# A change to a kernel

A Trainium2 kernel in Tile for eight cores. Each change is traced through the code before it is run; then its result is given, and at the end why.

## The inputs

From the reference program:

~~~python
D_MODEL = 1024
BATCH = 1
SEQ = 512
DEPTH = 2
EXPAND = 2
D_INNER = EXPAND * D_MODEL
HEAD_DIM = 64
ROPE_THETA = 500000.0
ROPE_DIM = HEAD_DIM // 4
BLOCK = 128
EPS = 1e-6
DA_WIDTH = D_INNER // 2
DA_VDIM = 2 * HEAD_DIM
DA_HEADS = DA_WIDTH // DA_VDIM
HG_WIDTH = D_INNER - DA_WIDTH
HG_EXPAND = 128
HG_HEADS = HG_WIDTH // HG_EXPAND
HG_CHUNK = 64
SW_HEADS = D_INNER // HEAD_DIM
SW_KV_HEADS = SW_HEADS // 8
SW_WINDOW = 128
N_EVEN = (DEPTH + 1) // 2
N_ODD = DEPTH // 2
EVEN_SIZES = (DA_WIDTH, DA_WIDTH, DA_WIDTH, DA_WIDTH,
              HG_WIDTH, HG_WIDTH, HG_WIDTH, HG_WIDTH, HG_WIDTH)
ODD_SIZES = (D_INNER, SW_KV_HEADS * HEAD_DIM, SW_KV_HEADS * HEAD_DIM, D_INNER)
EVEN_IN = sum(EVEN_SIZES)
ODD_IN = sum(ODD_SIZES)
kernel_name = "hybrid_diffattn_hgrn2_swa_encoder"
_drawn_inputs = setup_float32
def setup_float32(seed: int = 0) -> dict:
    key = jax.random.key(0)
    ks = jax.random.split(key, 16)
    f32 = jnp.float32
    nrm = lambda k, shp, sc: jax.random.normal(k, shp, f32) * sc
    return {
        "x": nrm(ks[0], (BATCH, SEQ, D_MODEL), 1.0),
        "norm_even": 1.0 + nrm(ks[1], (N_EVEN, D_MODEL), 0.02),
        "w_in_even": nrm(ks[2], (N_EVEN, D_MODEL, EVEN_IN), D_MODEL ** -0.5),
        "lambda_qk": nrm(ks[3], (N_EVEN, 4, HEAD_DIM), 0.1),
        "subln_w": 1.0 + nrm(ks[4], (N_EVEN, DA_VDIM), 0.02),
        "hgrn_norm_w": 1.0 + nrm(ks[5], (N_EVEN, HG_EXPAND), 0.02),
        "hgrn_lb_logits": nrm(ks[6], (2, N_EVEN, HG_WIDTH), 0.5),
        "w_out_even": nrm(ks[7], (N_EVEN, D_INNER, D_MODEL), D_INNER ** -0.5),
        "norm_odd": 1.0 + nrm(ks[8], (N_ODD, D_MODEL), 0.02),
        "w_in_odd": nrm(ks[9], (N_ODD, D_MODEL, ODD_IN), D_MODEL ** -0.5),
        "sink_logits": nrm(ks[10], (N_ODD, SW_HEADS), 0.5),
        "w_out_odd": nrm(ks[11], (N_ODD, D_INNER, D_MODEL), D_INNER ** -0.5),
        "final_norm": 1.0 + nrm(ks[12], (D_MODEL,), 0.02),
    }
def setup_float32(seed=0):
    import zlib
    import numpy as np
    out = dict(_drawn_inputs(seed))
    spreads = {}
    factors = {'norm_even': 3.165,
     'lambda_qk': 8.0,
     'subln_w': 8.0,
     'hgrn_norm_w': 6.455,
     'norm_odd': 8.0,
     'sink_logits': 8.0,
     'final_norm': 2.893}
    for name, (base, spread) in spreads.items():
        noise = np.random.default_rng([zlib.crc32(name.encode()), seed]).standard_normal(out[name].shape)
        drawn = base * np.exp(spread * noise) if base else spread * noise
        out[name] = __import__('jax').numpy.asarray(drawn.astype(out[name].dtype))
    for name, factor in factors.items():
        out[name] = (out[name] * factor).astype(out[name].dtype)
    return out
def setup_inputs():
    return {k: jnp.asarray(v).astype(jnp.bfloat16) for k, v in setup_float32(0).items()}
~~~

## The kernel

This version passes the check below. Parts that the changes do not touch are left out, as marked.

~~~python
import numpy as np
import ml_dtypes
from concourse import mybir
import concourse.bass as bass
from concourse.kernels.custom_comms.mesh import tile_mesh_alltoall_device
RG = [list(range(8))]
BF = mybir.dt.bfloat16
FH = mybir.dt.float16
F32 = mybir.dt.float32
U8 = mybir.dt.uint8
I32 = mybir.dt.int32
ENG = {mybir.EngineType.PE, mybir.EngineType.Activation, mybir.EngineType.DVE, mybir.EngineType.Pool}
# ... lines 13 to 15 left out
EPS = 1e-6
LAM_INIT = 0.2
HLEV = (1, 2, 4, 8, 16, 32, 64)
def input_shard_spec():
    return {"w_out_even": (None, None, "hbm"), "w_out_odd": (None, None, "hbm"),
# ... lines 21 to 35 stand in the diff
    m_next = np.where(f <= p, 0.0, -1e30)
    inv = 500000.0 ** (-np.arange(0, 16, 2, dtype=np.float32) / 16.0)
# ... lines 38 to 49 stand in the diff
    return cb, ch, np.concatenate(masks, axis=1)
def kernel(tc, ins, outs):
    nc = tc.nc
    cb_np, ch_np, mk_np = _consts()
    cb_d = nc.inline_tensor(cb_np, name="cbf")
    ch_d = nc.inline_tensor(ch_np, name="chf")
    mk_d = nc.inline_tensor(mk_np, name="hgmask")
    x, w1, wo1, w2, wo2 = ins["x"], ins["w_in_even"], ins["w_out_even"], ins["w_in_odd"], ins["w_out_odd"]
    V, A, G, T = nc.vector, nc.scalar, nc.gpsimd, nc.tensor
    dma = nc.sync.dma_start
# ... lines 60 to 73 stand in the diff
        half = pid % 2
        def wload(dst, src, c0, n):
            dma(out=dst, in_=src[0, :, bass.ds(c0, n)].rearrange("(k p) c -> p k c", p=128))
        w_f = sb.tile([128, 8, 128], BF, name="w_f")
        w_b = sb.tile([128, 8, 128], BF, name="w_b")
        w_q = sb.tile([128, 8, 128], BF, name="w_q")
        w_v = sb.tile([128, 8, 256], BF, name="w_v")
        w_qa = sb.tile([128, 8, 128], BF, name="w_qa")
        w_ka = sb.tile([128, 8, 128], BF, name="w_ka")
        w_g = sb.tile([128, 8, 256], BF, name="w_g")
        wload(w_q[:], w1, off + 4 * 1024, 128)
        wload(w_f[:], w1, off + 5 * 1024, 128)
        wload(w_b[:], w1, off + 6 * 1024, 128)
        mk = sb.tile([128, 7, 128], U8, name="mk")
# ... lines 88 to 94 stand in the diff
        dma(out=vec2[0:1, :], in_=ins["subln_w"][:, :])
        dma(out=vec2[1:2, :], in_=ins["hgrn_norm_w"][:, :])
        dma(out=vec2[2:6, :], in_=ins["norm_odd"][0, bass.ds(half * 512, 512)].rearrange("(k p) -> k p", p=128))
        wload(w_g[:, :, 0:128], w1, off + 3 * 1024, 128)
        wload(w_g[:, :, 128:256], w1, off + 8 * 1024, 128)
        lamt = sb.tile([128, 4, 64], BF, name="lamt")
        dma(out=lamt[:], in_=ins["lambda_qk"][0].flatten().unsqueeze(0).to_broadcast([128, 256]).rearrange("p (a b) -> p a b", a=4))
        xr = sb.tile([128, 512], BF, name="xr")
        dma(out=xr[:], in_=x[0, bass.ds(grp * 128, 128), bass.ds(half * 512, 512)])
        wo_e = sb.tile([128, 16, 512], BF, name="wo_e")
        for c in (1, 0):
            dma(out=wo_e[:, c * 8:(c + 1) * 8, :], in_=wo1[0, c * 1024:(c + 1) * 1024, :].rearrange("(k p) c -> p k c", p=128))
        w2q = sb.tile([128, 8, 256], BF, name="w2q")
        w2k = sb.tile([128, 8, 2, 64], BF, name="w2k")
        w2g = sb.tile([128, 8, 320], BF, name="w2g")
        kvo = grp * 64
        wload(w2q[:], w2, pid * 256, 256)
        wload(w2k[:, :, 0, :], w2, kvo + 2048, 64)
        wload(w2g[:, :, 0:256], w2, pid * 256 + 2560, 256)
        wload(w2g[:, :, 256:320], w2, kvo + 2304, 64)
        sink = sb.tile([128, 4], BF, name="sink")
        dma(out=sink[:], in_=ins["sink_logits"][:, :].to_broadcast([128, 4]))
        wfin = sb.tile([128, 512], BF, name="wfin")
        dma(out=wfin[:], in_=ins["final_norm"][bass.ds(half * 512, 512)].unsqueeze(0).to_broadcast([128, 512]))
        wo_o = sb.tile([128, 16, 512], BF, name="wo_o")
# ... lines 120 to 128 stand in the diff
        V.memset(ones32[:], 1.0)
        nhalf = sb.tile([128, 4], F32, name="nhalf")
        V.memset(nhalf[:], -0.5)
        def rstd_of(out, ss, scale, n, eng=None):
            t_ = wk.tile([128, 4], F32, name="rs_t")
            (eng or V).tensor_scalar(t_[:, 0:n], ss, scale, EPS, ALU.mult, ALU.add)
            G.tensor_tensor(out, t_[:, 0:n], nhalf[:, 0:n], ALU.pow)
        def gather(pairs):
            with tc.collective(replica_groups=RG, shared_outs=[o for o, _ in pairs], sems=len(pairs)) as cc:
                for (o, i), sem in zip(pairs, cc.sems):
                    cc.remote_dma_broadcast_einops(o, i, remote_sem=sem, repeat="R p f -> S p R f")
                for (o, i), sem in zip(pairs, cc.sems):
                    cc.wait_inc(sem, 16, acquire=[o])
        with tc.psum_pool(name="psA", bufs=1) as psp, tc.manual_schedule(engines=ENG):
            def bank(i, dt=F32):
                return psp.tile([128, 512] if dt == F32 else [128, 1024], dt, name=f"b{i}", tag=f"b{i}", bufs=1)
            rot = {}
            def nxt(role, banks, dt=F32):
                i = rot.get(role, 0)
                rot[role] = i + 1
                return bank(banks[i % len(banks)], dt)
            pj = lambda: nxt("pj", (0, 1))
            tp = lambda dt: nxt("t", (2,), dt)
            hp = lambda: nxt("h", (3, 4))
            sp_ = lambda: nxt("S", (5, 6))
            def warm(n):
                pw = nxt("w", (7,))
# ... lines 156 to 170 stand in the diff
            G.memset(one1[:], 1.0)
            pv = tp(BF)
            T.transpose(pv[:, 0:8], vec[0:8, :], identb[0:8, 0:8])
            nv = sb.tile([128, 8], F32, name="nv")
            V.tensor_copy(nv[:], pv[:, 0:8])
            hT = sb.tile([128, 8, 512], FH, name="hT", tag="hT")
            ssx = sb.tile([128, 4], F32, name="ssx")
            rsx = sb.tile([128, 4], F32, name="rsx")
            dgt = sb.tile([128, 4, 128], F32, name="dgt", tag="dgt")
            def diag_one(t):
                V.tensor_scalar(dgt[:, t, :], identb, rsx[:, t:t + 1], None, ALU.mult)
            for t in range(4):
                pt = bank((5, 6, 3, 4)[t], BF)
                for k in range(8):
                    T.transpose(pt[:, k * 128:(k + 1) * 128], xs[t][:, k * 128:(k + 1) * 128], identb)
                ts = slice(t * 128, (t + 1) * 128)
                junk = wk.tile([128, 1024], BF, name="junk")
                A.activation(junk[:], xs[t][:], AF.Square, accum_out=ssx[:, t:t + 1])
                rstd_of(rsx[:, t:t + 1], ssx[:, t:t + 1], 1.0 / 1024, 1, G)
                V.tensor_tensor(hT[:, :, ts], pt[:].rearrange("p (k c) -> p k c", k=8),
                                nv[:].unsqueeze(2).to_broadcast([128, 8, 128]), ALU.mult)
# ... lines 192 to 201 left out
            hk = lambda k: hT[:, k, :]
            def proj_cols(w_k, h_k, last=True):
                o = pj()
                for k in range(8):
                    mm(o[:], w_k(k), h_k(k), k == 0, last and k == 7)
                return o
            def proj_tok(w, t, n):
                o = pj()
                for k in range(8):
                    mm(o[:, 0:n], hT[:, k, t * 128:(t + 1) * 128], w[:, k, 0:n], k == 0, k == 7)
                return o
            QQ = sb.tile([128, 2, 512], FH, name="QQ")
            KK = sb.tile([128, 2, 512], FH, name="KK")
            Tl = {1 << i: sb.tile([128, 2, 512 >> i], F32, name=f"T{1 << i}") for i in range(9)}
            zq = proj_cols(lambda k: w_q[:, k, :], hk)
            prb = bank(7)
            for t in range(4):
                mm(prb[:, t * 128:(t + 1) * 128], ones32[:], dgt[:, t, :], True, True)
            rbc = sb.tile([128, 512], F32, name="rbc")
            A.activation(rbc[:], prb[:], AF.Copy)
            zf = proj_cols(lambda k: w_f[:, k, :], hk)
            def znorm(z):
                zn = sb.tile([128, 512], F32, name="zn", tag="zn", bufs=3)
                V.tensor_tensor(zn[:], z[:], rbc[:], ALU.mult)
                th_ = sb.tile([128, 512], F32, name="th", tag="th", bufs=3)
                A.activation(th_[:], zn[:], AF.Tanh, scale=0.5)
                return zn, th_
# ... lines 229 to 235 stand in the diff
            q2 = sb.tile([128, 512], FH, name="q2")
# ... lines 237 to 244 stand in the diff
            A.activation(KK[:, 1, :], thb[:], AF.Copy, scale=-0.5, bias=0.5)
# ... lines 246 to 258 stand in the diff
                a = tl[:]
                return bass.AP(a.tensor, a.offset, [list(a.ap[0]), [2 * h, 256 // h], [512 + h, 2], [1, h]])
            def tsel(tl, nb, h):
                a = tl[:]
                return bass.AP(a.tensor, a.offset + 1, [list(a.ap[0]), [2, nb // 2], [nb - 1, 2], [0, h]])
            Ad = sb.tile([128, 4, 128], FH, name="Ad")
            Ao = sb.tile([128, 4, 512], FH, name="Ao")
            lev = {}
            def diag_mm():
                pd = hp()
                for c in range(4):
                    mm(pd[:, c * 128:(c + 1) * 128], k0[:, c * 128:(c + 1) * 128], q2[:, c * 128:(c + 1) * 128], True, True)
                A.activation(Ad[:].rearrange("p c t -> p (c t)"), pd[:], AF.Copy)
            def level_mm(i):
                h = 1 << i
                if h <= 64:
                    pl = hp()
                    lev[i] = pl
                    for c in range(4):
                        cs = slice(c * 128, (c + 1) * 128)
                        oc, qb, qf = halves(pl[:, cs], h), halves(QQ[:, 0, cs], h), halves(QQ[:, 1, cs], h)
                        mm(oc[:, :, 1, :], KK[:, 0, cs], qf[:, :, 1, :], True, True)
                        mm(oc[:, :, 0, :], KK[:, 1, cs], qb[:, :, 0, :], True, True)
                    return
                n = h
                for b0 in range(0, 512, 2 * h):
                    for s2 in range(b0, b0 + 2 * h, 256):
                        pl = hp()
                        todo = []
                        for s in (s2, s2 + 128):
                            left = s < b0 + h
                            t0 = b0 + h if left else b0
                            o0 = (s - s2) // 128 * 256
                            mm(pl[:, o0:o0 + n], KK[:, 0 if left else 1, s:s + 128], QQ[:, 1 if left else 0, t0:t0 + n], True, True)
                            todo.append((s // 128, t0, o0))
# ... lines 294 to 299 stand in the diff
                nb = 512 // h
                qv = pair(QQ, h)
                V.tensor_tensor(qv, qv, tsel(Tl[h], nb, h), ALU.mult)
                t4 = Tl[h][:].rearrange("p a (b two) -> p a b two", two=2)
# ... lines 304 to 323 stand in the diff
                    mm(pm_[r:r + 1, b * 128:(b + 1) * 128], nm[:, b:b + 1], ident, True, True)
                A.activation(qz_[r:r + 1, c, :], pm_[r:r + 1, :], AF.Copy)
# ... lines 326 to 332 stand in the diff
                A.activation(th[:], o[:, 0:256], AF.Tanh, scale=rsh[:, t:t + 1])
                V.scalar_tensor_tensor(g2[:, t, :], th[:], 1.0, o[:, 0:256], ALU.add, ALU.mult)
            def da_max(c, bs):
                for b in bs:
                    s_ = sp_()
                    mm(s_[:], qz[:, c, b * 128:(b + 1) * 128], kz[:, c, :], True, True)
                    V.tensor_reduce(nm16[c][:, b:b + 1], s_[:], AX.X, ALU.max, negate=True)
            pT = [sb.tile([128, 4, 512], FH, name=f"pT{c}") for c in range(2)]
            def da_exp(c):
                for k in range(4):
# ... lines 343 to 399 stand in the diff
            gproj(3)
            pv2 = tp(BF)
            T.transpose(pv2[:, 0:6], vec2[0:6, :], identb[0:6, 0:6])
            nv2 = sb.tile([128, 6], F32, name="nv2")
            V.tensor_copy(nv2[:], pv2[:, 0:6])
            V.tensor_scalar(nv2[:, 0:1], nv2[:, 0:1], 0.5 * (1.0 - LAM_INIT), None, ALU.mult)
            V.tensor_scalar(nv2[:, 1:2], nv2[:, 1:2], 0.5, None, ALU.mult)
            lprod = sb.tile([128, 2, 64], F32, name="lprod")
            lam4 = lamt[:].rearrange("p (a two) b -> p a two b", two=2)
            V.tensor_mul(lprod[:], lam4[:, :, 0, :], lam4[:, :, 1, :])
            lsum = sb.tile([128, 2], F32, name="lsum")
            V.reduce_sum(lsum[:], lprod[:], axis=AX.X)
            lexp = sb.tile([128, 2], F32, name="lexp")
            A.activation(lexp[:], lsum[:], AF.Exp)
# ... lines 414 to 423 stand in the diff
                A.activation(d4[:, 0:2], src[0], AF.Copy, scale=scale)
                V.tensor_scalar(d4[:, 2:4], src[1], scale, None, ALU.mult)
            def square_sum(dst, src):
                jk = wk.tile([128, 128], BF, name="jk")
                A.activation(jk[:], src, AF.Square, accum_out=dst)
            def head_out(o_ap, ssq, goff, scale, name):
                rs_ = wk.tile([128, 4], F32, name="rsh")
                rstd_of(rs_[:], ssq, 1.0 / 128, 4)
                V.tensor_mul(rs_[:], rs_[:], rsx[:])
                on = wk.tile([128, 4, 128], FH, name="on")
                pts = [tp(FH), bank(5, FH)]
                for t in range(4):
                    V.scalar_tensor_tensor(on[:, t, :], o_ap[:, t, :], rs_[:, t:t + 1], g2[:, t, goff:goff + 128], ALU.mult, ALU.mult)
                    T.transpose(pts[t // 2][:, t % 2 * 128:(t % 2 + 1) * 128], on[:, t, :], ident)
                oT = sb.tile([128, 8, 128], FH, name=name)
                dup_evac(oT, pts, scale)
                oR = sb.tile([128, 8, 128], FH, name=name + "r")
                tile_mesh_alltoall_device(tc, oR[:], oT[:], replica_groups=RG)
                return oR
            po = hp()
            ssqh = sb.tile([128, 4], F32, name="ssqh")
            for b in range(4):
                for c in range(4):
                    lhs = Ad[:, c, :] if b == c else Ao[:, c, b * 128:(b + 1) * 128]
                    mm(po[:, b * 128:(b + 1) * 128], lhs, vh[:, c, :], c == 0, c == 3)
# ... lines 449 to 476 stand in the diff
                mm(py[:, d * 128:(d + 1) * 128], xr[:, d * 128:(d + 1) * 128], identb, False, False)
            def out_proj(part, src):
                for s in range(8):
# ... lines 480 to 486 stand in the diff
            V.tensor_tensor(x1w[:], py[:].rearrange("p (d f) -> p d f", d=4), nv2[:, 2:6].unsqueeze(2).to_broadcast([128, 4, 128]), ALU.mult)
            sq = sb.tile([128, 512], BF, name="sq")
            A.activation(sq[:], py[:], AF.Square)
            pss = tp(F32)
            for d in range(4):
                mm(pss[:, 0:1], sq[:, d * 128:(d + 1) * 128], ones[:, 0:1], d == 0, d == 3)
            ssl = sb.tile([128, 1], F32, name="ssl")
            V.tensor_copy(ssl[:], pss[:, 0:1])
            x1a = sb.tile([128, 8, 512], FH, name="x1a", tag="hT")
            ssa = sb.tile([128, 8, 1], F32, name="ssa")
            gather([(x1a[:], x1w[:].rearrange("p d f -> p (d f)")), (ssa[:], ssl[:])])
            x1u = sb.tile([128, 512], FH, name="x1u")
            A.activation(x1u[:], py[:], AF.Copy)
            warm(14)
            x1v = x1a[:].rearrange("p (g a) (d f) -> p a d g f", a=2, d=4)
            xk = lambda k: x1v[:, k // 4, k % 4, :, :]
            nsink8 = sb.tile([128, 4], F32, name="nsink8")
            V.tensor_scalar(nsink8[:], sink[:], -8.0, None, ALU.mult)
            sinkf = sb.tile([128, 4], F32, name="sinkf")
            V.tensor_scalar(sinkf[:], sink[:], 1.0, None, ALU.mult)
            sst = sb.tile([128, 4], F32, name="sst")
            V.reduce_sum(sst[:], ssa[:].rearrange("p (g a) o -> p g (a o)", a=2), axis=AX.X)
            rso = sb.tile([128, 4], F32, name="rso")
            rstd_of(rso[:], sst[:], 1.0 / 1024, 4)
            dg2 = diag_tok(rso[:])
# ... lines 512 to 537 stand in the diff
                for k in range(8):
                    mm(o[:, 0:320], x1a[:, 2 * t + k // 4, (k % 4) * 128:(k % 4 + 1) * 128], w2g[:, k, :], k == 0, k == 7)
                A.activation(vo[:, t, 0:64], o[:, 256:320], AF.Copy, scale=rso[:, t:t + 1])
                th = wk.tile([128, 256], F32, name="thg")
                A.activation(th[:], o[:, 0:256], AF.Tanh, scale=rso2[:, t:t + 1])
# ... lines 543 to 553 stand in the diff
                if b < 3:
                    mm(s_[:, n - 128:n], identb, m_next, False, True)
                return s_, n
            mxs = [sb.tile([128, 4], F32, name=f"mx{hh}") for hh in range(4)]
# ... lines 558 to 564 stand in the diff
                pm_ = nxt("pm2", (4,))
                neg_max_row(pm_, nm2[hh], qz2[hh // 2], hh % 2)
            pT2 = [sb.tile([128, 4, 384], FH, name=f"pT2{hh}") for hh in range(4)]
# ... lines 568 to 574 stand in the diff
                j, c = hh // 2, hh % 2
                p_ = pT2[hh]
                po2 = nxt("o2", (0, 1))
                for b in range(4):
                    k0_, k1_ = win[b]
                    for k in range(k0_, k1_):
                        qo = (b - win[k][0]) * 128
                        mm(po2[:, b * 66:(b + 1) * 66], p_[:, k, qo:qo + 128], vo[:, k, :], k == k0_, k == k1_ - 1)
                es = wk.tile([128, 4], F32, name="es")
                A.activation(es[:], nm2[hh][:], AF.Exp, scale=0.125, bias=sinkf[:, hh:hh + 1])
                pov = po2[:, 0:264].rearrange("p (b v) -> p b v", b=4)
                sm = wk.tile([128, 4], F32, name="sm")
                V.tensor_tensor(sm[:], pov[:, :, 64], es[:], ALU.add)
                rc = wk.tile([128, 4], F32, name="rc")
                V.reciprocal(rc[:], sm[:])
                V.tensor_mul(rc[:], rc[:], rso2[:])
                gr = wk.tile([128, 4, 64], FH, name="gr")
                V.tensor_tensor(gr[:], pov[:, :, 0:64], rc[:].unsqueeze(2).to_broadcast([128, 4, 64]), ALU.mult)
                V.tensor_tensor(ob[j][:, :, c * 64:(c + 1) * 64], gr[:], go[:, :, hh * 64:(hh + 1) * 64], ALU.mult)
            o2R = []
            def send(j):
                pts = [tp(FH), bank(4, FH)]
                for b in range(4):
                    T.transpose(pts[b // 2][:, b % 2 * 128:(b % 2 + 1) * 128], ob[j][:, b, :], ident)
                o2T = sb.tile([128, 8, 128], FH, name=f"o2T{j}")
                dup_evac(o2T, pts, one1[:, 0:1])
# ... lines 601 to 620 stand in the diff
            head2(1)
# ... lines 622 to 628 stand in the diff
            def final_mm(j):
                for s in range(8):
                    mm(pf[:], o2R[j][:, s, :], wo_o[:, 2 * s + j, :], False, j == 1 and s == 7)
            head2(3)
# ... lines 633 to 635 left out
            fin = sb.tile([128, 512], FH, name="fin")
            V.tensor_tensor(fin[:], pf[:], wfin[:], ALU.mult)
            jf = sb.tile([128, 512], BF, name="jf")
            sf = sb.tile([128, 1], F32, name="sf")
            A.activation(jf[:], pf[:], AF.Square, accum_out=sf[:])
            sfa = sb.tile([128, 8, 1], F32, name="sfa")
            fall = sb.tile([128, 8, 512], FH, name="fall", tag="hT")
            gather([(fall[:], fin[:]), (sfa[:], sf[:])])
            sft = sb.tile([128, 4], F32, name="sft")
            V.reduce_sum(sft[:], sfa[:].rearrange("p (g a) o -> p g (a o)", a=2), axis=AX.X)
            rf = sb.tile([128, 4], F32, name="rf")
            rstd_of(rf[:], sft[:], 1.0 / 1024, 4)
            res = [sb.tile([128, 1024], BF, name=f"res{g}", tag=f"xs{g}") for g in range(4)]
            ov = outs[0][0].rearrange("(g p) c -> p g c", p=128)
            for g in (0, 3, 1, 2):
                src = fall[:, 2 * g:2 * g + 2, :].rearrange("p a f -> p (a f)")
# ... lines 652 to 656 left out
~~~

## The check

Each version is built for the chip and then run in the instruction-level simulator with its race detector on. The run must end, and the outputs must be finite and agree with the reference within bounds. A version can fail by a data race, a semaphore race, a deadlock, NaN or inf, wrong values, a read of memory that it has not written, or a refusal by the build. The simulator fills memory that was never written with NaN and refuses most reads of bytes that still belong to an earlier tile. Tile gives a tile its slot at its first write; tiles of one tag take their slots in the order in which the code first writes them, while other ready work may be reordered; a deadlock over slots is found when the kernel is built.

## Change 1, to the kernel above

~~~diff
--- before.py
+++ after.py
@@ -21,15 +21,11 @@
             "sink_logits": (None, ("core_a", "core_b", "hbm"))}
 def _consts():
     ident = np.eye(128, dtype=np.float32)
-    scat = np.zeros((3, 2, 128, 128), np.float32)
-    for m, pairs in enumerate((((0, 0), (1, 64)), ((2, 0), (3, 64)), ((4, 0), (4, 64)))):
-        for grp, base in pairs:
-            for d in range(16):
-                scat[m, 0, 16 * grp + d, base + d] = 1.0
-            for d in range(8):
-                scat[m, 1, 16 * grp + d + 8, base + d] = -1.0
-                scat[m, 1, 16 * grp + d, base + d + 8] = 1.0
-    scat = scat.transpose(2, 0, 1, 3).reshape(128, 768)
+    rot = np.zeros((128, 128), np.float32)
+    for base in (0, 64):
+        for d in range(8):
+            rot[base + d + 8, base + d] = -1.0
+            rot[base + d, base + d + 8] = 1.0
     p = np.arange(128)[:, None]
     f = np.arange(128)[None, :]
     m_prev = np.where(f >= p, 0.0, -1e30)
@@ -38,12 +34,12 @@
     ang = np.arange(512, dtype=np.float32)[None, :] * inv[:, None]
     C = np.zeros((128, 512), np.float32)
     S = np.zeros((128, 512), np.float32)
-    for base in range(0, 80, 8):
+    for base in (0, 8, 64, 72):
         C[base:base + 8] = np.cos(ang) - 1.0
         S[base:base + 8] = np.sin(ang)
     ones = np.ones((128, 128), np.float32)
     cb = np.concatenate([ident, m_prev, m_next], axis=1).astype(ml_dtypes.bfloat16)
-    ch = np.concatenate([ident, ones, scat, C, S], axis=1).astype(np.float16)
+    ch = np.concatenate([ident, ones, rot, C, S], axis=1).astype(np.float16)
     masks = []
     for h in HLEV:
         masks.append(((p // (2 * h) == f // (2 * h)) & (p // h != f // h)).astype(np.uint8))
@@ -60,14 +56,15 @@
     def mm(out, lhsT, rhs, start, stop):
         T.matmul(out, lhsT, rhs, start=start, stop=stop, skip_group_check=True)
     with tc.sbuf_pool(name="sb", bufs=1) as sb, tc.sbuf_pool(name="wk", bufs=2) as wk:
+        xs = [sb.tile([128, 1024], BF, name=f"xs{t}", tag=f"xs{t}") for t in range(4)]
         cb = sb.tile([128, 384], BF, name="cb")
-        dma(out=cb[:], in_=cb_d[:, :])
         vec = sb.tile([8, 128], BF, name="vec")
         vec2 = sb.tile([6, 128], BF, name="vec2")
+        dma(out=xs[0][:], in_=x[0, 0:128, :])
+        dma(out=cb[:], in_=cb_d[:, :])
         dma(out=vec[:], in_=ins["norm_even"][0].rearrange("(k p) -> k p", p=128))
-        xs = [sb.tile([128, 1024], BF, name=f"xs{t}", tag=f"xs{t}") for t in range(4)]
-        for t in range(4):
-            (dma if t % 2 == 0 else nc.scalar.dma_start)(out=xs[t][:], in_=x[0, t * 128:(t + 1) * 128, :])
+        for t in range(1, 4):
+            dma(out=xs[t][:], in_=x[0, t * 128:(t + 1) * 128, :])
         pid = nc.sync.partition_id()
         off = pid * 128
         grp = pid // 2
@@ -88,7 +85,7 @@
         dma(out=mk[:], in_=mk_d[:, :].rearrange("p (h c) -> p h c", h=7))
         wload(w_qa[:], w1, off, 128)
         wload(w_ka[:], w1, off + 1024, 128)
-        ch = sb.tile([128, 1024 + 1024], FH, name="ch")
+        ch = sb.tile([128, 384 + 1024], FH, name="ch")
         dma(out=ch[:], in_=ch_d[:, :])
         wload(w_v[:, :, 0:128], w1, off + 7 * 1024, 128)
         wload(w_v[:, :, 128:256], w1, off + 2 * 1024, 128)
@@ -120,9 +117,8 @@
         for c in range(2):
             dma(out=wo_o[:, c * 8:(c + 1) * 8, :], in_=wo2[0, c * 1024:(c + 1) * 1024, :].rearrange("(k p) c -> p k c", p=128))
         identb, m_prev, m_next = cb[:, 0:128], cb[:, 128:256], cb[:, 256:384]
-        ident, ones = ch[:, 0:128], ch[:, 128:256]
-        scat = lambda m, r: ch[:, 256 + (2 * m + r) * 128:384 + (2 * m + r) * 128]
-        Ct, St = ch[:, 1024:1536], ch[:, 1536:2048]
+        ident, ones, rot_ = ch[:, 0:128], ch[:, 128:256], ch[:, 256:384]
+        Ct, St = ch[:, 384:896], ch[:, 896:1408]
         scr = sb.tile([128, 512], BF, name="scr")
         V.memset(scr[:], 0.0)
         ones32 = sb.tile([128, 128], F32, name="ones32")
@@ -156,15 +152,17 @@
                 for i in range(n):
                     mm(pw[:], scr[:, 0:128], scr[:], True, True)
             warm(5)
-            w_r = sb.tile([128, 8, 128], BF, name="w_r")
-            G.memset(w_r[:, :, 64:128], 0.0)
-            qz = sb.tile([128, 2, 512], FH, name="qz")
-            G.memset(qz[64:128, 0, :], 0.0)
-            G.memset(qz[0:64, 1, :], 0.0)
-            qz2 = [sb.tile([128, 2, 512], FH, name=f"qz2{j}") for j in range(2)]
-            for j in range(2):
-                G.memset(qz2[j][64:128, 0, :], 0.0)
-                G.memset(qz2[j][0:64, 1, :], 0.0)
+            def padded(name):
+                t_ = sb.tile([128, 2, 512], FH, name=name)
+                G.memset(t_[64:128, 0, :], 0.0)
+                G.memset(t_[0:64, 1, :], 0.0)
+                return t_
+            qz = padded("qz")
+            kz = padded("kz")
+            G.memset(kz[64:65, 0, :], 1.0)
+            G.memset(kz[0:1, 1, :], 1.0)
+            va = sb.tile([128, 4, 130], FH, name="va")
+            G.memset(va[:, :, 128:130], 1.0)
             vo = sb.tile([128, 4, 66], FH, name="vo")
             G.memset(vo[:, :, 64:66], 1.0)
             one1 = sb.tile([128, 1], F32, name="one1")
@@ -229,7 +227,6 @@
             def next_totals(h):
                 tv = Tl[h][:].rearrange("p a (b two) -> p a b two", two=2)
                 G.tensor_tensor(Tl[2 * h][:], tv[:, :, :, 0], tv[:, :, :, 1], ALU.mult)
-            G.tensor_copy(w_r[:, :, 0:32].rearrange("p k (c d) -> p k c d", c=2), w_qa[:].rearrange("p k (c d) -> p k c d", c=2)[:, :, :, 0:16])
             zqn, thq = znorm(zq)
             zb = proj_cols(lambda k: w_b[:, k, :], hk)
             _, thf = znorm(zf)
@@ -237,8 +234,7 @@
             V.scalar_tensor_tensor(q2[:], thq[:], 1.0, zqn[:], ALU.add, ALU.mult)
             V.tensor_scalar(Tl[1][:, 1, :], thf[:], 0.5, 0.5, ALU.mult, ALU.add)
             A.activation(KK[:, 0, :], thf[:], AF.Copy, scale=-0.5, bias=0.5)
-            G.tensor_copy(w_r[:, :, 32:64].rearrange("p k (c d) -> p k c d", c=2), w_ka[:].rearrange("p k (c d) -> p k c d", c=2)[:, :, :, 0:16])
-            pr = proj_cols(lambda k: w_r[:, k, :], hk)
+            pq = proj_cols(lambda k: w_qa[:, k, :], hk, False)
             _, thb = znorm(zb)
             V.tensor_mul(QQ[:, 1, :], q2[:], Tl[1][:, 1, :])
             V.tensor_scalar(Tl[1][:, 0, :], thb[:], 0.5, 0.5, ALU.mult, ALU.add)
@@ -246,13 +242,20 @@
             V.tensor_mul(QQ[:, 0, :], q2[:], Tl[1][:, 0, :])
             k0 = sb.tile([128, 512], FH, name="k0")
             V.tensor_tensor(k0[:], KK[:, 0, :], KK[:, 1, :], ALU.add)
-            ra = sb.tile([128, 512], FH, name="ra", tag="ra")
-            rb = sb.tile([128, 512], FH, name="rb", tag="rb")
-            V.tensor_tensor(ra[:], pr[:], Ct, ALU.mult)
-            V.tensor_tensor(rb[:], pr[:], St, ALU.mult)
-            def add_rope(o, m, ra_, rb_):
-                mm(o[:], scat(m, 0), ra_[:], False, False)
-                mm(o[:], scat(m, 1), rb_[:], False, True)
+            def rope_terms(o):
+                ra = sb.tile([128, 512], FH, name="ra", tag="ra", bufs=2)
+                rb = sb.tile([128, 512], FH, name="rb", tag="rb", bufs=2)
+                V.tensor_tensor(ra[:], o[:], Ct, ALU.mult)
+                V.tensor_tensor(rb[:], o[:], St, ALU.mult)
+                return ra, rb
+            def add_rope(o, terms):
+                mm(o[:], ident, terms[0][:], False, False)
+                mm(o[:], rot_, terms[1][:], False, True)
+            def fill(planes, o, rb_, name):
+                f_ = sb.tile([128, 512], FH, name=name, tag="fullqk", bufs=2)
+                V.tensor_tensor(f_[:], o[:], rb_[:], ALU.mult)
+                A.activation(planes[0:64, 0, :], f_[0:64, :], AF.Copy)
+                A.activation(planes[64:128, 1, :], f_[64:128, :], AF.Copy)
             def halves(ap, h):
                 return ap.rearrange("p (b two h) -> p b two h", two=2, h=h)
             def pair(tl, h):
@@ -294,6 +297,13 @@
                         for c, t0, o0 in todo:
                             A.activation(Ao[:, c, t0:t0 + n], pl[:, o0:o0 + n], AF.Copy)
             def merge(i):
+                h = 1 << i
+                if h >= 32:
+                    src = lev[i][:].rearrange("p (c t) -> p c t", c=4)
+                    for s in range(0, 128, h):
+                        t0 = s ^ h
+                        A.activation(Ad[s:s + h, :, t0:t0 + h], src[s:s + h, :, t0:t0 + h], AF.Copy)
+                    return
                 V.copy_predicated(Ad[:], mk[:, i:i + 1, :].to_broadcast([128, 4, 128]), lev[i][:].rearrange("p (c t) -> p c t", c=4))
             def update(i):
                 h = 1 << i
@@ -304,20 +314,10 @@
                 for plane, side, tf in ((0, 0, t4[:, 1, :, 1]), (1, 1, t4[:, 0, :, 0])):
                     kv = halves(KK[:, plane, :], h)[:, :, side, :]
                     G.tensor_tensor(kv, kv, tf.unsqueeze(2).to_broadcast([128, nb // 2, h]), ALU.mult)
-            kz = sb.tile([128, 2, 512], FH, name="kz")
             vh = sb.tile([128, 4, 128], FH, name="vh")
-            va = sb.tile([128, 4, 128], FH, name="va")
             g2 = sb.tile([128, 4, 256], FH, name="g2")
             nm16 = [sb.tile([128, 4], FH, name=f"nm16{c}") for c in range(2)]
             pm = {}
-            def fill_q(qz_, o, rb_):
-                V.tensor_tensor(qz_[0:64, 0, :], o[0:64, :], rb_[0:64, :], ALU.mult)
-                V.tensor_tensor(qz_[64:128, 1, :], o[64:128, :], rb_[64:128, :], ALU.mult)
-            def fill_k(kz_, o, rb_):
-                V.tensor_tensor(kz_[:, 0, :], o[:], rb_[:], ALU.mult)
-                A.activation(kz_[:, 1, :], kz_[:, 0, :], AF.Copy)
-                G.memset(kz_[64:65, 0, :], 1.0)
-                G.memset(kz_[0:1, 1, :], 1.0)
             def neg_max_row(pm_, nm, qz_, c):
                 r = 64 * (1 - c)
                 for b in range(4):
@@ -326,7 +326,7 @@
             def vproj(t):
                 o = proj_tok(w_v, t, 256)
                 A.activation(vh[:, t, :], o[:, 0:128], AF.Copy, scale=rsh[:, t:t + 1])
-                A.activation(va[:, t, :], o[:, 128:256], AF.Copy, scale=rsx[:, t:t + 1])
+                A.activation(va[:, t, 0:128], o[:, 128:256], AF.Copy, scale=rsx[:, t:t + 1])
             def gproj(t):
                 o = proj_tok(w_g, t, 256)
                 th = wk.tile([128, 256], F32, name="thg")
@@ -343,57 +343,58 @@
                     s_ = sp_()
                     mm(s_[:], kz[:, c, k * 128:(k + 1) * 128], qz[:, c, :], True, True)
                     A.activation(pT[c][:, k, :], s_[:], AF.Exp, scale=0.125)
+            diag_mm()
             level_mm(0)
-            diag_mm()
-            pq = proj_cols(lambda k: w_qa[:, k, :], hk, False)
-            add_rope(pq, 0, ra, rb)
             update(0)
             next_totals(1)
             next_totals(2)
-            level_mm(1)
             merge(0)
             pk = proj_cols(lambda k: w_ka[:, k, :], hk, False)
-            add_rope(pk, 1, ra, rb)
+            tq = rope_terms(pq)
+            level_mm(1)
             update(1)
             next_totals(4)
             next_totals(8)
-            fill_q(qz, pq, rbc)
+            merge(1)
+            add_rope(pq, tq)
+            vproj(0)
+            tk = rope_terms(pk)
             level_mm(2)
-            merge(1)
             update(2)
             next_totals(16)
             next_totals(32)
-            vproj(0)
+            merge(2)
+            fill(qz, pq, rbc, "qf")
+            add_rope(pk, tk)
             vproj(1)
-            fill_k(kz, pk, rbc)
             level_mm(3)
-            merge(2)
             update(3)
             next_totals(64)
             next_totals(128)
+            merge(3)
+            fill(kz, pk, rbc, "kf")
             vproj(2)
             vproj(3)
+            level_mm(4)
+            update(4)
+            merge(4)
             da_max(0, (0, 1))
-            level_mm(4)
-            merge(3)
-            update(4)
+            gproj(0)
+            level_mm(5)
+            update(5)
+            merge(5)
             da_max(0, (2, 3))
-            level_mm(5)
+            gproj(1)
+            level_mm(6)
+            update(6)
+            merge(6)
             pm = bank(7)
             neg_max_row(pm, nm16[0], qz, 0)
-            merge(4)
-            update(5)
             da_max(1, (0, 1))
-            level_mm(6)
-            merge(5)
-            update(6)
+            level_mm(7)
+            update(7)
+            da_max(1, (2, 3))
             da_exp(0)
-            da_max(1, (2, 3))
-            level_mm(7)
-            merge(6)
-            update(7)
-            gproj(0)
-            gproj(1)
             level_mm(8)
             neg_max_row(pm, nm16[1], qz, 1)
             gproj(2)
@@ -414,10 +415,10 @@
             nlam = sb.tile([128, 1], F32, name="nlam")
             V.scalar_tensor_tensor(nlam[:], lexp[:, 1:2], -LAM_INIT, lexp[:, 0:1], ALU.add, ALU.subtract)
             G.tensor_copy(w2k[:, :, 1, :], w2k[:, :, 0, :])
-            w_r2 = sb.tile([128, 8, 128], BF, name="w_r2")
-            G.memset(w_r2[:, :, 80:128], 0.0)
-            G.tensor_copy(w_r2[:, :, 0:64].rearrange("p k (c d) -> p k c d", c=4), w2q[:].rearrange("p k (c d) -> p k c d", c=4)[:, :, :, 0:16])
-            G.tensor_copy(w_r2[:, :, 64:80], w2k[:, :, 0, 0:16])
+            qz2 = [padded("qz20"), padded("qz21")]
+            kz2 = padded("kz2")
+            G.memset(kz2[64:65, 0, :], 1.0)
+            G.memset(kz2[0:1, 1, :], 1.0)
             def dup_evac(dst, pts, scale):
                 d4 = dst[:].rearrange("p (g a) f -> p g a f", a=2)
                 src = [t_[:, 0:256].rearrange("p (g f) -> p g f", g=2).unsqueeze(2).to_broadcast([128, 2, 2, 128]) for t_ in pts]
@@ -449,28 +450,38 @@
                 square_sum(ssqh[:, b:b + 1], po[:, b * 128:(b + 1) * 128])
             ohR = head_out(po[:].rearrange("p (t v) -> p t v", t=4), ssqh[:], 128, nv2[:, 1:2], "oh")
             da_exp(1)
-            psum_o = [bank(0), bank(1)]
-            psm = bank(7)
-            for c in range(2):
-                for b in range(4):
-                    for k in range(4):
-                        mm(psm[:, c * 4 + b:c * 4 + b + 1], pT[c][:, k, b * 128:(b + 1) * 128], ones[:, 0:1], k == 0, k == 3)
-            for b in range(4):
-                for c in range(2):
-                    for k in range(4):
-                        mm(psum_o[c][:, b * 128:(b + 1) * 128], pT[c][:, k, b * 128:(b + 1) * 128], va[:, k, :], k == 0, k == 3)
-            rec = sb.tile([128, 8], F32, name="rec")
-            V.reciprocal(rec[:], psm[:, 0:8])
-            V.tensor_scalar(rec[:, 4:8], rec[:, 4:8], nlam[:, 0:1], None, ALU.mult)
+            ov_ = [bank(0), bank(1), bank(7)]
+            def ov_slot(c, b):
+                return (ov_[c], b * 130) if b < 3 else (ov_[2], c * 130)
+            def da_av(c, b):
+                t_, o0 = ov_slot(c, b)
+                for k in range(4):
+                    mm(t_[:, o0:o0 + 130], pT[c][:, k, b * 128:(b + 1) * 128], va[:, k, :], k == 0, k == 3)
+            rec = sb.tile([128, 4, 2], F32, name="rec")
             oda = sb.tile([128, 4, 128], F32, name="oda")
             ssqa = sb.tile([128, 4], F32, name="ssqa")
+            rsa = sb.tile([128, 4], F32, name="rsa")
+            onA = sb.tile([128, 4, 128], FH, name="onA")
+            def da_diff(b):
+                (t0_, o0), (t1_, o1) = ov_slot(0, b), ov_slot(1, b)
+                V.reciprocal(rec[:, b, 0:1], t0_[:, o0 + 128:o0 + 129])
+                V.reciprocal(rec[:, b, 1:2], t1_[:, o1 + 128:o1 + 129])
+                V.tensor_scalar(rec[:, b, 1:2], rec[:, b, 1:2], nlam[:, 0:1], None, ALU.mult)
+                t1 = wk.tile([128, 128], F32, name="t1")
+                A.activation(t1[:], t1_[:, o1:o1 + 128], AF.Copy, scale=rec[:, b, 1:2])
+                V.scalar_tensor_tensor(oda[:, b, :], t0_[:, o0:o0 + 128], rec[:, b, 0:1], t1[:], ALU.mult, ALU.add)
+                square_sum(ssqa[:, b:b + 1], oda[:, b, :])
+                rstd_of(rsa[:, b:b + 1], ssqa[:, b:b + 1], 1.0 / 128, 1, G)
+                G.tensor_mul(rsa[:, b:b + 1], rsa[:, b:b + 1], rsx[:, b:b + 1])
+            def da_gate(b, pts):
+                V.scalar_tensor_tensor(onA[:, b, :], oda[:, b, :], rsa[:, b:b + 1], g2[:, b, 0:128], ALU.mult, ALU.mult)
+                T.transpose(pts[b // 2][:, b % 2 * 128:(b % 2 + 1) * 128], onA[:, b, :], ident)
             for b in range(4):
-                t1 = wk.tile([128, 128], F32, name="t1")
-                A.activation(t1[:], psum_o[1][:, b * 128:(b + 1) * 128], AF.Copy, scale=rec[:, 4 + b:5 + b])
-                V.scalar_tensor_tensor(oda[:, b, :], psum_o[0][:, b * 128:(b + 1) * 128], rec[:, b:b + 1], t1[:], ALU.mult, ALU.add)
-                if b > 0:
-                    square_sum(ssqa[:, b - 1:b], oda[:, b - 1, :])
-            square_sum(ssqa[:, 3:4], oda[:, 3, :])
+                da_av(0, b)
+            for b in range(4):
+                da_av(1, b)
+            for b in range(4):
+                da_diff(b)
             py = hp()
             mm(py[:], scr[:, 0:128], scr[:], True, False)
             for d in range(4):
@@ -480,7 +491,13 @@
                     for d in range(4):
                         mm(py[:, d * 128:(d + 1) * 128], wo_e[:, part * 8 + s, d * 128:(d + 1) * 128], src[:, s, :], False, part == 0 and s == 7)
             out_proj(1, ohR)
-            oaR = head_out(oda[:], ssqa[:], 0, nv2[:, 0:1], "oa")
+            ptsA = [tp(FH), bank(5, FH)]
+            for b in range(4):
+                da_gate(b, ptsA)
+            oaT = sb.tile([128, 8, 128], FH, name="oa")
+            dup_evac(oaT, ptsA, nv2[:, 0:1])
+            oaR = sb.tile([128, 8, 128], FH, name="oar")
+            tile_mesh_alltoall_device(tc, oaR[:], oaT[:], replica_groups=RG)
             warm(5)
             out_proj(0, oaR)
             x1w = sb.tile([128, 4, 128], FH, name="x1w")
@@ -512,26 +529,22 @@
             rso2 = sb.tile([128, 4], F32, name="rso2")
             V.tensor_scalar(rso2[:], rso[:], 0.5, None, ALU.mult)
             pj = lambda: nxt("pj2", (0, 1, 2))
-            pr2 = proj_cols(lambda k: w_r2[:, k, :], xk)
             w2k_ = w2k[:].rearrange("p k a c -> p k (a c)")
             pk2 = proj_cols(lambda k: w2k_[:, k, :], xk, False)
             prb2 = bank(7)
             mm(prb2[:], ones32[:], dg2, True, True)
             rbc2 = sb.tile([128, 512], F32, name="rbc2")
             A.activation(rbc2[:], prb2[:], AF.Copy)
-            ra2 = sb.tile([128, 512], FH, name="ra2", tag="ra")
-            rb2 = sb.tile([128, 512], FH, name="rb2", tag="rb")
-            V.tensor_tensor(ra2[:], pr2[:], Ct, ALU.mult)
-            V.tensor_tensor(rb2[:], pr2[:], St, ALU.mult)
-            kz2 = sb.tile([128, 2, 512], FH, name="kz2")
+            tk2 = rope_terms(pk2)
             pq2 = [None, None]
             pq2[0] = proj_cols(lambda k: w2q[:, k, 0:128], xk, False)
-            add_rope(pk2, 2, ra2, rb2)
-            fill_k(kz2, pk2, rbc2)
-            add_rope(pq2[0], 0, ra2, rb2)
-            fill_q(qz2[0], pq2[0], rbc2)
+            add_rope(pk2, tk2)
+            fill(kz2, pk2, rbc2, "kf2")
+            tq20 = rope_terms(pq2[0])
             pq2[1] = proj_cols(lambda k: w2q[:, k, 128:256], xk, False)
-            add_rope(pq2[1], 1, ra2, rb2)
+            add_rope(pq2[0], tq20)
+            fill(qz2[0], pq2[0], rbc2, "qf20")
+            tq21 = rope_terms(pq2[1])
             go = sb.tile([128, 4, 256], FH, name="go")
             def gproj2(t):
                 o = pj()
@@ -543,11 +556,12 @@
                 V.scalar_tensor_tensor(go[:, t, :], th[:], 1.0, o[:, 0:256], ALU.add, ALU.mult)
             win = [(max(0, b - 1), min(4, b + 2)) for b in range(4)]
             nm2 = [sb.tile([128, 4], FH, name=f"nm2{hh}") for hh in range(4)]
-            s2p = lambda: nxt("S2", (5, 6, 3))
-            def scores(b, lhsT, rhs):
+            smax = lambda: nxt("S2", (5, 6))
+            sexp = lambda: nxt("S3", (3, 7))
+            def scores(b, lhsT, rhs, pool_):
                 k0_, k1_ = win[b]
                 n = (k1_ - k0_) * 128
-                s_ = s2p()
+                s_ = pool_()
                 mm(s_[:, 0:n], lhsT, rhs[:, k0_ * 128:k1_ * 128], True, False)
                 if b > 0:
                     mm(s_[:, 0:128], identb, m_prev, False, b == 3)
@@ -558,7 +572,7 @@
             def row_max(hh, bs):
                 j, c = hh // 2, hh % 2
                 for b in bs:
-                    s_, n = scores(b, qz2[j][:, c, b * 128:(b + 1) * 128], kz2[:, c, :])
+                    s_, n = scores(b, qz2[j][:, c, b * 128:(b + 1) * 128], kz2[:, c, :], smax)
                     V.tensor_reduce(mxs[hh][:, b:b + 1], s_[:, 0:n], AX.X, ALU.max, negate=True)
             def max_rows(hh):
                 V.tensor_scalar(nm2[hh][:], mxs[hh][:], nsink8[:, hh:hh + 1], None, ALU.min)
@@ -568,7 +582,7 @@
             def exps(hh):
                 j, c = hh // 2, hh % 2
                 for k in range(4):
-                    s_, n = scores(k, kz2[:, c, k * 128:(k + 1) * 128], qz2[j][:, c, :])
+                    s_, n = scores(k, kz2[:, c, k * 128:(k + 1) * 128], qz2[j][:, c, :], sexp)
                     A.activation(pT2[hh][:, k, 0:n], s_[:, 0:n], AF.Exp, scale=0.125)
             ob = [sb.tile([128, 4, 128], FH, name=f"ob{j}") for j in range(2)]
             def head2(hh):
@@ -601,20 +615,23 @@
                 r_ = sb.tile([128, 8, 128], FH, name=f"o2R{j}")
                 tile_mesh_alltoall_device(tc, r_[:], o2T[:], replica_groups=RG)
                 o2R.append(r_)
-            fill_q(qz2[1], pq2[1], rbc2)
+            gproj2(0)
+            add_rope(pq2[1], tq21)
             row_max(0, (0, 1, 2, 3))
-            gproj2(0)
+            gproj2(1)
+            fill(qz2[1], pq2[1], rbc2, "qf21")
+            row_max(1, (0, 1, 2, 3))
             max_rows(0)
-            row_max(1, (0, 1, 2, 3))
+            gproj2(2)
             exps(0)
-            gproj2(1)
+            row_max(2, (0, 1))
             max_rows(1)
-            gproj2(2)
-            row_max(2, (0, 1, 2, 3))
+            row_max(2, (2, 3))
+            gproj2(3)
             exps(1)
+            row_max(3, (0, 1))
             max_rows(2)
-            gproj2(3)
-            row_max(3, (0, 1, 2, 3))
+            row_max(3, (2, 3))
             head2(0)
             exps(2)
             max_rows(3)
@@ -622,7 +639,7 @@
             exps(3)
             send(0)
             head2(2)
-            pf = bank(7)
+            pf = bank(6)
             mm(pf[:], scr[:, 0:128], scr[:], True, False)
             for d in range(4):
                 mm(pf[:, d * 128:(d + 1) * 128], x1u[:, d * 128:(d + 1) * 128], ident, False, False)
~~~

### Trace

1. Hunks in order.
- `_consts`: `scat` (768 columns) becomes `rot` (128 columns); C and S fill rows 0-15 and 64-79.
- Loads: `xs` is allocated first, and all x loads go on sync.
- `ch` shrinks to 1408 columns and its slices move.
- Setup: `w_r` goes; `padded` makes `qz` and `kz`; `va` becomes [128,4,130] with ones in columns 128-129.
- Projections: `pr` goes and `pq = proj_cols(..., False)` takes its place. `rope_terms` and `fill` are new, and `add_rope` is rewritten.
- `merge`: for h >= 32, ScalarE copies replace the predicated copy.
- Interleave: `level_mm`, `update`, `merge`, `vproj`, `fill`, `da_max` and `gproj` get a new order, touching banks 0, 1, 3, 4, 5, 6, 7.
- Odd-layer setup: `w_r2` goes; `kz2` and `qz2` are padded.
- Attention output: `ov_` on banks 0, 1, 7, with `da_av`, `da_diff`, `da_gate`.
- Odd layer: rope and fill from `pk2` and `pq2`; score pools (5,6) and (3,7); `pf` moves to bank 6.

2. Constants. 128+128+128+512+512 = 1408, which equals `384 + 1024`. `St = ch[:, 896:1408]` ends on the edge. For d=0, base=64, `rot[72, 64] = -1` and `rot[64, 72] = 1`. With `out = lhsT.T @ rhs`, output row 64 receives -rb[72] and row 72 receives +rb[64]; `S` has the same sine on both rows. Adding ident times o*(cos-1) gives o*cos. The rotation is correct, and rows 16-63 get zero.

3. Is reading `o` between matmuls legal? `rope_terms` reads `pq` after eight matmuls with stop False, and `add_rope` then adds with start False. The Trainium skill's PSUM page allows a synchronised read of a partial sum, and VectorE reads leave the written bits alone. No other tile starts in that bank while the tile lives. The values hold.

4. Padding. `padded` zeroes [64:128, plane 0] and [0:64, plane 1]; `fill` writes exactly the other halves. `kz[64:65,0]` and `kz[0:1,1]` are set to 1.0 after the zeroing and `fill` does not overwrite them. `neg_max_row` uses r=64 for c=0 and r=0 for c=1, matching those rows. All rows are written before the score matmuls.

5. `merge` for h=32: s=0,32,64,96 give t0=32,0,96,64. For h=64: s=0,64 give t0=64,0. Those are the off-diagonal blocks of the mask, starting on quadrants, and `level_mm` wrote those columns. Correct, and legal on ScalarE.

6. Projection banks: `pj = lambda: nxt("pj", (0, 1))` with one slot per `tag=f"b{i}"`. Counting printed calls: zq 0 on bank 0, zf 1 on bank 1, zb 2 on bank 0, `pq` 3 on bank 1, `pk` 4 on bank 0, `vproj(0)` 5 on bank 1, `vproj(1)` 6 on bank 0, `vproj(2)` 7 on bank 1. If lines 192-201 held an extra call, every index would shift together, so `pq` and `vproj(0)` share a bank either way.

7. Who needs bank 1 when `vproj(0)` is written? The last reader of `pq` is `V.tensor_tensor(f_[:], o[:], rb_[:], ALU.mult)` inside `fill(qz, pq, rbc, "qf")`. That call stands after `vproj(0)`, `level_mm(2)`, `update(2)` and `merge(2)`. A slot is released only after all accessors, so the first matmul of `vproj(0)` waits for this VectorE read.

8. Can VectorE reach that read? Its order after `merge(1)` is: two multiplies of `rope_terms(pk)`, the QQ multiply of `update(2)`, `V.copy_predicated(Ad[:], ..., lev[2]...)` of `merge(2)`, then the multiply in `fill`.
- The rope multiplies need `pk`'s matmuls, which precede `vproj(0)` on TensorE; they run.
- `update(2)` with h=4 rewrites plane 0 side 0 and plane 1 side 1 of QQ, the columns that `level_mm(2)` reads, so it waits for `level_mm(2)`.
- `merge(2)` reads `lev[2]`, which only `level_mm(2)` writes.

9. Can TensorE reach `level_mm(2)`? Its code order is `add_rope(pq, tq)`, the `vproj(0)` matmuls, then `level_mm(2)`. The block is `tc.manual_schedule(engines=ENG)` and ENG holds PE, Activation, DVE and Pool. If each listed engine keeps written order, the ring closes: `vproj(0)` waits for `fill`, `fill` stands behind `merge(2)`, `merge(2)` needs `level_mm(2)`, and `level_mm(2)` stands behind `vproj(0)`.

10. Does the old order have the same shape? There `pq` was on bank 0 and `fill_q` came before `vproj(0)`. `pk` was on bank 1 and `vproj(1)` came just before `fill_k`. VectorE work ahead of `fill_k` needed at most `level_mm(2)`, already issued before `vproj(0)`. A forward wait existed there, but no ring.

11. The other projection: `pk` on bank 0 is last read by `fill(kz, pk, rbc, "kf")`, after `update(3)` and `merge(3)`. `vproj(1)` takes bank 0 before `level_mm(3)`. This is a second ring of the same kind: `vproj(1)`, `fill` of kf, `merge(3)`, `level_mm(3)`. The early rounds are free: `pk`'s own bank 0 held `zb`, whose read in `znorm(zb)` comes earlier.

12. Level banks: `diag_mm` 3, level 0 on 4, level 1 on 3, level 2 on 4. Level 1 needs the `Ad` copy, and level 2 needs `merge(0)`. Both stand earlier, so nothing hangs here.

13. Attention output: slots of 130 columns end at 390 in banks 0 and 1 and at 260 in bank 7, all within 512. A later start clears bits only, while earlier groups are finished, so their data stays. `da_diff` gives GpSimd only SBUF operands. `t1` and `rec` are written before use.

14. Odd layer: `pk2` 0, `pq2[0]` 1, `pq2[1]` 2, `gproj2(0)` 0, `gproj2(1)` 1, `gproj2(2)` 2. Each has its `fill` written before the reuse: `fill(qz2[1], ...)` stands before `gproj2(2)`. `pf` on bank 6 follows the last `row_max`. This half is free of the ring found above.

15. Weighing. Arithmetic, padding and bank widths hold. The bank 1 reuse by `vproj(0)` closes a wait ring that needs no particular timing, only written order on TensorE and VectorE, and bank 0 has a second one. The doubt left is whether the builder could move `level_mm(2)` ahead of `vproj(0)`, which the manual schedule speaks against. The forecast is a deadlock over slots, found at build.

Verdict before the run: it deadlocks (chance of passing: 12 in 100).

### Result

The version deadlocked.

~~~text
concourse.bass_interp.DeadlockException: Deadlock detected!
Tile b1_399 (needed by I-400, InstMatmult from kernel.py::57) is waiting for a slot of tag 'b1' (without tag= or offset=, a tile's tag is its name) of pool 'psA' (bufs=1); all of that tag's slots are held by b1_321.
If the tiles on a line above must be live at the same time, raise bufs= for their tag or give some of them another tag.
Core 0, ins I-401, InstMatmult from kernel.py::57 deadlocked waiting for instruction I-400, InstMatmult from kernel.py::57 to start in instruction I-401
Core 0, ins I-402, InstMatmult from kernel.py::57 deadlocked waiting for instruction I-401, InstMatmult from kernel.py::57 to start in instruction I-402
Core 0, ins I-408, InstActivation from kernel.py::328 deadlocked waiting for instruction I-407, InstMatmult from kernel.py::57 to complete in instruction I-408
Core 0, ins I-409, InstActivation from kernel.py::329 deadlocked waiting for instruction I-407, InstMatmult from kernel.py::57 to complete in instruction I-409
Core 0, ins I-409, InstActivation from kernel.py::329 deadlocked waiting for instruction I-408, InstActivation from kernels/tile_own
~~~

## Trying a fix

Steps 7 to 9 found this: b1_321 is `pq`, b1_399 is the tile of `vproj(0)`, I-400 to I-407 its matmuls and lines 328 and 329 its evacuations. Step 11 names the twin, `vproj(1)`. Each must follow the `fill` that frees its bank.

~~~diff
--- before.py
+++ after.py
@@ -358,5 +358,4 @@
             merge(1)
             add_rope(pq, tq)
-            vproj(0)
             tk = rope_terms(pk)
             level_mm(2)
@@ -367,5 +366,5 @@
             fill(qz, pq, rbc, "qf")
             add_rope(pk, tk)
-            vproj(1)
+            vproj(0)
             level_mm(3)
             update(3)
@@ -374,4 +373,5 @@
             merge(3)
             fill(kz, pk, rbc, "kf")
+            vproj(1)
             vproj(2)
             vproj(3)
~~~

TensorE now issues `level_mm(2)` before `vproj(0)` and `level_mm(3)` before `vproj(1)`, so VectorE can reach both `fill` reads and free banks 1 and 0. The order of `pj` tiles and their banks is unchanged, and no tile is added. The odd layer's reuses each follow their `fill`. The remaining risk is a second fault in the unexecuted part, such as the attention output or the score pools; the printed order shows no further ring. Chance of passing: 85 in 100.

The patched version passed the check.

The run confirms the order: no ring is left over banks 1 and 0, though the patched version was not run on a chip. The patch cures the fault and keeps the whole change except the places of two calls. The sentence "Each must follow the `fill` that frees its bank" asks for more than the rings do. By the printed order it is enough that `level_mm(2)` stands ahead of `vproj(0)` on TensorE, and that `add_rope(pk, tk)` and `level_mm(3)` stand ahead of `vproj(1)`. In the kernel before the change, `vproj(1)` stood ahead of `fill_k`, and that version passed. The two moves ran together, so neither is proven alone.

## Why change 1 failed

The rule comes from the code and the message: with `bufs=1`, a new tile's first write waits for the last use of the tile that held the slot, and `manual_schedule` holds each listed engine to written order. Before the change, `fill_q` stood ahead of `vproj(0)`, and nothing ahead of `fill_k` needed a level later than `level_mm(2)`, which stood before both `vproj` calls.

On a chip. The build stops while the instructions are being ordered, so no program exists and nothing reaches a chip.

The trace in hindsight. The forecast was right. Steps 7 to 9 decided it, and they hold.

Step 9 rested on an assumption, "If each listed engine keeps written order"; the deadlock supports it. Step 6 counted past left-out lines, and the tag `b1` agrees with it. The second ring, in step 11, follows from the code but was not run on its own.

To carry over. When a change reorders work in a manually scheduled kernel, recount which earlier tile of its tag each new tile evicts. Then check that no use of the old tile waits, through its operands or through the work ahead of it on its engine, for anything that stands behind the new tile's first write on the engine that makes this write.
